# A change to a kernel

A Trainium2 kernel in Tile. Each change is traced through the code before it is run; then its result is given, and at the end why.

## The inputs

From the reference program:

~~~python
D_MODEL = 1024
BATCH = 1
SEQ = 256
DEPTH = 2
N_MIXERS = 2
N_NSA_LAYERS = (DEPTH + 1) // 2
N_DIFF_LAYERS = DEPTH // 2
HEAD_DIM = 64
ROPE_DIM = HEAD_DIM // 4
ROPE_THETA = 500000.0
NSA_HEADS = D_MODEL // HEAD_DIM
NSA_GROUPS = 4
NSA_HPG = NSA_HEADS // NSA_GROUPS
CMP_BLOCK = 32
CMP_STRIDE = 16
CMP_HIDDEN = 2 * HEAD_DIM
SEL_BLOCK = 64
SEL_TOPK = 16
WINDOW = 512
NSA_Q_CHUNK = 64
NSA_Q_W = NSA_HEADS * HEAD_DIM
NSA_KV_W = NSA_GROUPS * HEAD_DIM
NSA_IN = NSA_Q_W + 6 * NSA_KV_W + 3 * NSA_HEADS
DIFF_HEADS = D_MODEL // (2 * HEAD_DIM)
DIFF_V_DIM = 2 * HEAD_DIM
DIFF_W = DIFF_HEADS * 2 * HEAD_DIM
DIFF_IN = 3 * DIFF_W
ATT_BLOCK = 128
D_FF = 4 * D_MODEL
EPS = 1e-6
NEG_INF = -1e30
SEL_FORCE = 1e6
kernel_name = "hybrid_nsa_diffattn_adaln_trunk"
~~~

The reference program's inputs, by name, type and shape:

~~~text
x: float32 [1, 256, 1024]
c: float32 [1, 1024]
positions: int32 [1, 256]
ln_mix_g: float32 [2, 1024]
ln_mlp_g: float32 [2, 1024]
w_ada: float32 [2, 1024, 6144]
b_ada: float32 [2, 6144]
w_mlp_in: float32 [2, 1024, 4096]
w_mlp_out: float32 [2, 4096, 1024]
nsa_w_in: float32 [1, 1024, 2608]
nsa_b_gate: float32 [1, 48]
nsa_q_gain: float32 [1, 64]
nsa_k_gain: float32 [1, 3, 64]
nsa_pe_k: float32 [1, 32, 64]
nsa_w_ck1: float32 [1, 2048, 128]
nsa_w_ck2: float32 [1, 128, 64]
nsa_pe_v: float32 [1, 32, 64]
nsa_w_cv1: float32 [1, 2048, 128]
nsa_w_cv2: float32 [1, 128, 64]
nsa_w_out: float32 [1, 1024, 1024]
diff_w_in: float32 [1, 1024, 3072]
diff_q_gain: float32 [1, 64]
diff_k_gain: float32 [1, 64]
diff_lq1: float32 [1, 64]
diff_lk1: float32 [1, 64]
diff_lq2: float32 [1, 64]
diff_lk2: float32 [1, 64]
diff_subln_g: float32 [1, 128]
diff_w_out: float32 [1, 1024, 1024]
~~~

## The kernel

This version passes the check below. Parts that the changes do not touch are left out, as marked.

~~~python
import math
from contextlib import ExitStack
import concourse.bass as bass
import concourse.tile as tile
from concourse import mybir
from concourse._compat import with_exitstack
F32 = mybir.dt.float32
F32R = mybir.dt.float32r
I32 = mybir.dt.int32
AF = mybir.ActivationFunctionType
ALU = mybir.AluOpType
AX = mybir.AxisListType
PSUM = bass.MemoryType.PSUM
P = 128
D = 1024
KT = D // P
S = 256
DFF = 4096
EPS = 1e-6
NEG = -1e30
LAM_INIT = 0.8 - 0.6 * math.exp(-0.3 * 1)
RND = 12582912.0
INV2PI = 0.15915494309189535
PI2 = (6.28125, 0.0019350051879882812, 3.0199157663446334e-07)
HALF_PI = 1.5707963267948966
@with_exitstack
def body(ctx: ExitStack, tc: tile.TileContext, a):
    nc = tc.nc
    vec, act, pool, pe = nc.vector, nc.scalar, nc.gpsimd, nc.tensor
    cp = ctx.enter_context(tc.tile_pool(name="cp", bufs=1))
    wp = ctx.enter_context(tc.tile_pool(name="wp", bufs=1))
    tp = ctx.enter_context(tc.tile_pool(name="tp", bufs=1))
    ap_ = ctx.enter_context(tc.tile_pool(name="ap", bufs=1))
    sp = ctx.enter_context(tc.tile_pool(name="sp", bufs=1))
    pp = ctx.enter_context(tc.tile_pool(name="pp", bufs=1, space=PSUM))
    def bank(tag="tr"):
        return pp.tile([P, 512], F32, name=tag, tag=tag, bufs={"acc": 4, "sc": 2, "tr": 2}[tag])
    def tmp():
        return tp.tile([P, 512], F32, name="t", tag="t", bufs=8)
    def w4(name, dt=F32):
        return wp.tile([P, 1024], dt, name=name, tag="w", bufs=31)
    def q4():
        return w4("q4").rearrange("p (i s) -> p i s", i=4)
    def z4():
        return w4("z4", F32R).rearrange("p (i s) -> p i s", i=4)
    def small(shape, name, bufs=3, dt=F32):
        return sp.tile(shape, dt, name=name, tag=name, bufs=bufs)
    def split(h, l, src):
        act.copy(h, src)
        vec.tensor_tensor(l, src, h.bitcast(F32), op=ALU.subtract)
    def mm3(out, x, w, start, stop):
        pe.matmul(out, x[0], w[0], start=start, stop=False, skip_group_check=True)
        pe.matmul(out, x[0], w[1], start=False, stop=False, skip_group_check=True)
        pe.matmul(out, x[1], w[0], start=False, stop=stop, skip_group_check=True)
    look, ahead_dma = [3], [16]
    items, units = [], []
    pos = {"dma": 0, "unit": 0}
    def k2(r):
        return r.rearrange("p (k n) -> p k n", k=2)
    def k4(r):
        return r.rearrange("p (k n) -> p k n", k=4)
    def whole(r):
        return r
    def plan(*srcs, n=1024):
        items.append(srcs)
        units.append(("w", len(items) - 1, n))
        return len(units) - 1
    def plan_ada(l, c0, fin):
        st = {}
        for k in range(KT):
            items.append([(whole, a["w_ada"][l, k * P : (k + 1) * P, c0 : c0 + 1024])])
            units.append(("a", len(items) - 1, st, k, fin))
    def plan_ada_pe(src, fin):
        for j in range(4):
            items.append(src(j))
        units.append(("p", len(items) - 4, fin))
    def plan_first(j):
        def src(i):
            w = a["w_ada"][0, 256 * i : 256 * i + 256].rearrange("(k p) n -> p k n", p=P)
            return [((lambda r, e=e: k2(r)[:, :, 256 * e : 256 * e + 256]), w[:, :, c0 : c0 + 256])
                    for e, c0 in enumerate((256 * j, D + 256 * j))]
        def fin(acc):
            cs = ada_cols_pe(acc)
            set_shift(0, 0, 2 * j, cs[:, 0:2])
            set_scale(0, 0, 2 * j, cs[:, 2:4])
        plan_ada_pe(src, fin)
    done = {}
    raws = {}
    def issue(n):
        while pos["dma"] < min(len(items), n):
            i = pos["dma"]
            pos["dma"] += 1
            raws[i] = w4("wr")
            for f, src in items[i]:
                nc.sync.dma_start(f(raws[i]), src)
# ... lines 96 to 133 left out
    def done_to(u, hold=None):
        while pos["unit"] <= u:
            do_unit(hold)
    def use(u):
        ahead = 0
        for v in range(u, len(units)):
            if units[v][0] == "w":
                ahead += 1
                if ahead > look[0] - 1:
                    break
            done_to(v)
        h, l = done.pop(u)
        return lambda c, w: (h[:, c : c + w], l[:, c : c + w])
    def weave(side, fill):
        for n in side:
            for _ in range(n or 0):
                next(fill, None)
        for _ in fill:
            pass
    def chain(*gens):
        for g in gens:
            yield from g
    ident = cp.tile([P, P], F32, name="ident")
    consts = cp.tile([P, 384 + 8 + 34 + 8], F32, name="consts")
# ... lines 158 to 162 left out
    NR = 44
# ... lines 164 to 167 left out
    xt = cp.tile([P, 2, D], F32, name="xt")
# ... lines 169 to 182 left out
    nhalf = cp.tile([P, 1], F32, name="nhalf")
    vec.memset(nhalf, -0.5)
    onesP = cp.tile([P, P], F32, name="onesP")
    vec.memset(onesP, 1.0)
    vec.memset(rows, 0.0)
    condz = cp.tile([P, 8, 32], F32, name="condz")
# ... lines 189 to 191 left out
    def rsqrt_mean(ss, w, shape, name):
        m, r, t = (small(shape, name + c) for c in "mrt")
        vec.tensor_scalar(m, ss, 1.0 / w, EPS, op0=ALU.mult, op1=ALU.add)
        act.activation(t, m, AF.Ln)
        act.activation(r, t, AF.Exp, scale=-0.5)
        vec.tensor_tensor(t, r, r, op=ALU.mult)
        vec.tensor_tensor(t, t, m, op=ALU.mult)
        vec.tensor_scalar(t, t, -0.5, 1.5, op0=ALU.mult, op1=ALU.add)
        vec.tensor_tensor(r, r, t, op=ALU.mult)
        return r
# ... lines 202 to 205 left out
    cex = small([P, 8], "cex", 1)
    act.activation(cex, ccol, AF.Exp, scale=-1.0)
    vec.tensor_scalar(cex, cex, 1.0, None, op0=ALU.add)
    vec.reciprocal(cex, cex)
    cond = cp.tile([P, 8], F32, name="cond")
    vec.tensor_tensor(cond, ccol, cex, op=ALU.mult)
    vec.tensor_copy(condz[:, :, 0], cond)
    modA, modB = {}, {}
    for l in range(2):
        for m in range(2):
            modA[l, m] = cp.tile([P, 8], F32, name=f"mA{l}{m}")
            modB[l, m] = cp.tile([P, 8], F32, name=f"mB{l}{m}")
    gates_row = {}
    def ada_cols_pe(acc):
        bk = bank()
        for b in range(4):
            pe.transpose(bk[:, b * P : (b + 1) * P], acc[:, b * P : (b + 1) * P], ident)
        cs = small([P, 8], "acs", 2)[:, 0:4]
        vec.reduce_sum(cs, bk.rearrange("p (b r s) -> p b r s", b=4, s=32)[:, :, :, 0], axis=AX.X)
        return cs
    def ada_cols(acc):
        bk = bank()
        for c in range(4):
            pe.matmul(bk[32 * c : 32 * c + 32, 0:256], onesP[:, 0:32], acc[:, 256 * c : 256 * c + 256], start=True,
                      stop=True, skip_group_check=True, tile_position=(0, 32 * c))
        row = tmp()[:, 0:256]
        act.copy(row, bk[:, 0:256])
        bk = bank()
# ... lines 234 to 239 left out
    def set_shift(l, m, k0, cs):
        n = cs.shape[1]
        b0 = 48 * l + 24 * m + k0
        vec.tensor_tensor(modB[l, m][:, k0 : k0 + n], cs, bcol[:, b0 : b0 + n], op=ALU.add)
    def set_scale(l, m, k0, cs):
        n = cs.shape[1]
        b0 = 48 * l + 24 * m + 8 + k0
        c0 = 96 + 16 * m + 8 * l + k0
        A = modA[l, m][:, k0 : k0 + n]
        vec.tensor_tensor(A, cs, bcol[:, b0 : b0 + n], op=ALU.add)
        vec.scalar_tensor_tensor(A, A, 1.0, bcol[:, c0 : c0 + n], op0=ALU.add, op1=ALU.mult)
    def fin_shift(l, m):
        return lambda acc: set_shift(l, m, 0, ada_cols(acc))
    def fin_scale(l, m):
        return lambda acc: set_scale(l, m, 0, ada_cols(acc))
    def gate_bias(l, m):
        g = cp.tile([P, D], F32, name="g", tag="g", bufs=1)
        c0 = (2 + 3 * m) * D
        nc.gpsimd.dma_start(g, a["b_ada"][l : l + 1, c0 : c0 + D].to_broadcast([P, D]))
        return g
    def gate_half(g, n, acc):
        bk = bank()
        pe.matmul(bk, onesP, acc, start=True, stop=True)
        ns = slice(n * 512, (n + 1) * 512)
        vec.tensor_tensor(g[:, ns], bk, g[:, ns], op=ALU.add)
    def fin_gate(l, m):
        def f(acc):
            g = gate_bias(l, m)
            for n in range(2):
                gate_half(g, n, acc[:, n * 512 : (n + 1) * 512])
            gates_row[l, m] = g
        return f
    def plan_part_pe(l, m, j):
        g = {}
        def src(n):
            c0 = (3 * m + j) * D + 512 * n
            return lambda i: [(k2, a["w_ada"][l, 256 * i : 256 * i + 256, c0 : c0 + 512]
                               .rearrange("(k p) n -> p k n", p=P))]
        def fin(n):
            def f(acc):
                if j < 2:
                    (set_shift, set_scale)[j](l, m, 4 * n, ada_cols_pe(acc))
                    return
                if n == 0:
                    g[0] = gate_bias(l, m)
                gate_half(g[0], n, acc)
                gates_row[l, m] = g[0]
            return f
        return [lambda n=n: plan_ada_pe(src(n), fin(n)) for n in range(2)]
    def plan_part(l, m, j):
        fin = (fin_shift(l, m), fin_scale(l, m), fin_gate(l, m))[j]
        plan_ada(l, (3 * m + j) * D, fin)
    w_in = a["nsa_w_in"].rearrange("o (k p) n -> p (o k) n", p=P)
    w_dif = a["diff_w_in"].rearrange("o (k p) n -> p (o k) n", p=P)
    w_no = a["nsa_w_out"].rearrange("o (f h i d) n -> (o f) h d i n", f=2, h=2, i=4)
    w_do = a["diff_w_out"].rearrange("o (f i p) n -> p (o f) i n", f=2, i=4)
    def plan_rows(src3, c0, parts=((), (), (), ())):
        us = []
        for i in range(4):
            us.append(plan((k2, src3[:, 2 * i : 2 * i + 2, c0 : c0 + 512])))
            for q in parts[i]:
                q()
        return us
    def plan_nsa_out(f, n):
        return [plan(*[((lambda r, h=h: k2(r[64 * h : 64 * h + 64])), w_no[f, h, :, 2 * e : 2 * e + 2, n * 512 : (n + 1) * 512])
                       for h in range(2)]) for e in range(2)]
    def plan_diff_out(f, n):
        return [plan((k2, w_do[:, f, 2 * e : 2 * e + 2, n * 512 : (n + 1) * 512])) for e in range(2)]
    U = {}
    for k in range(KT):
        if k == 0:
            plan_first(0)
            U["first", 0] = len(units) - 1
        U["kv", k] = [plan((lambda r, n=n: r[:, 0:n], w_in[:, k, c0 : c0 + n]), n=n)
                      for c0, n in ((1024, 1024), (2048, 560))]
        if k in (1, 3, 5):
            plan_first((k + 1) // 2)
            U["first", (k + 1) // 2] = len(units) - 1
    U["q", 0] = plan_rows(w_in, 0)
    g1, h2, c2 = (plan_part_pe(0, m, j) for m, j in ((0, 2), (1, 0), (1, 1)))
    U["q", 1] = plan_rows(w_in, 512, ((), g1[0:1], (), g1[1:2]))
    U["o", 0] = plan_nsa_out(0, 0)
    h2[0]()
    h2[1]()
    U["o", 0] += plan_nsa_out(0, 1)
    c2[0]()
    c2[1]()
    U["o", 1] = plan_nsa_out(1, 0) + plan_nsa_out(1, 1)
    def plan_mlp(l, extra):
        w1 = a["w_mlp_in"][l].rearrange("(k p) n -> p k n", p=P)
        w2 = a["w_mlp_out"][l].rearrange("(f p) n -> p f n", p=P)
        NB = DFF // 512
        def up(b):
            for f2 in range(2):
                c0 = b * 512 + f2 * 256
                U["up", l, b, f2] = [plan((k4, w1[:, 4 * e : 4 * e + 4, c0 : c0 + 256])) for e in range(2)]
        def down(b):
            for n in range(2):
                U["dn", l, b, n] = [plan((k2, w2[:, 4 * b + 2 * e : 4 * b + 2 * e + 2, n * 512 : (n + 1) * 512]))
                                    for e in range(2)]
        up(0)
        for b in range(1, NB):
            up(b)
            if extra and b > 1:
                plan_part(*extra.pop(0))
            down(b - 1)
        down(NB - 1)
    plan_mlp(0, [(0, 1, 2), (1, 0, 0), (1, 0, 1), (1, 1, 0)])
    g1, c2 = (plan_part_pe(1, m, j) for m, j in ((0, 2), (1, 1)))
    fills = {1: g1, 2: c2}
    for j, nm in enumerate(("k", "q", "v", "k", "q", "v")):
        c0 = {"q": 0, "k": 1024, "v": 2048}[nm] + 512 * (j // 3)
        U["d" + nm, j // 3] = plan_rows(w_dif, c0, ((), fills[j][0:1], (), fills[j][1:2]) if j in fills else [()] * 4)
    for f in range(2):
        U["do", f] = plan_diff_out(f, 0) + plan_diff_out(f, 1)
    plan_mlp(1, [(1, 1, 2)])
    def sum_sq(t, n, ss):
        act.activation(tmp(), xt[:, t, n * 512 : (n + 1) * 512], AF.Square, accum_out=ss[:, 0, n : n + 1])
        if n == 0:
            vec.tensor_scalar(ss[:, 1, 0:1], ss[:, 0, 0:1], 1.0 / D, EPS, op0=ALU.mult, op1=ALU.add)
        else:
            vec.scalar_tensor_tensor(ss[:, 1, 1:2], ss[:, 0, 1:2], 1.0 / D, ss[:, 1, 0:1], op0=ALU.mult, op1=ALU.add)
    pows = []
    def norm_rows(t, ss):
        r = small([P, 1], "lnr")
        pows.append(pool.tensor_tensor(r, ss[:, 1, 1:2], nhalf, op=ALU.pow))
        xh = [tmp(), tmp()]
        vec.tensor_scalar(xh[0], xt[:, t, 0:512], r, None, op0=ALU.mult)
        act.mul(xh[1], xt[:, t, 512:1024], r)
        return xh
    bcol = cp.tile([P, P], F32, name="bcol")
    hh = ap_.tile([P, KT, S], F32R, name="hh", tag="hh")
    hl = ap_.tile([P, KT, S], F32R, name="hl", tag="hl")
    hf4 = [w4("hf").rearrange("p (k s) -> p k s", k=4) for _ in range(2)]
    issue(8)
    sss = [small([P, 2, 2], "lnss") for _ in range(2)]
    for t in range(2):
        for n in range(2):
            sum_sq(t, n, sss[t])
# ... lines 379 to 406 left out
    gbg = cp.tile([P, 128], F32, name="gbg")
    for c0, src in ((0, a["nsa_q_gain"][:, 0:16]), (16, a["nsa_k_gain"][0, 1:2, 0:16]), (32, a["nsa_k_gain"][0, 2:3, 0:16]),
                    (48, a["diff_q_gain"][:, 0:16]), (64, a["diff_k_gain"][:, 0:16]), (80, a["nsa_b_gate"])):
        n = src.shape[1]
        nc.gpsimd.dma_start(gbg[:, c0 : c0 + n], src.to_broadcast([P, n]))
    for j, n in enumerate(("diff_lq1", "diff_lq2", "diff_lk1", "diff_lk2")):
        nc.gpsimd.dma_start(rows[40 + j : 41 + j, 0:64], a[n])
    b_kc, b_vc, b_ks = bank("acc"), bank("acc"), bank("acc")
    b_m = [bank("acc"), bank("sc")]
    b_v = [bank("sc"), bank("tr")]
    def modulate(k):
        hk = hf4[k // 4][:, k % 4]
        i = act.activation(hk, hk, AF.Identity, scale=modA[0, 0][:, k : k + 1], bias=modB[0, 0][:, k : k + 1])
        split(hh[:, k], hl[:, k], hk)
        return i
    def kv_products(k):
        wu = [done.pop(u) for u in U["kv", k]]
        def w_(c, n):
            return tuple(z[:, c % 1024 : c % 1024 + n] for z in wu[c // 1024])
        st, sp_ = k == 0, k == KT - 1
        x_ = hh[:, k], hl[:, k]
        for bk, c0 in ((b_kc, 0), (b_vc, 256)):
            for m in range(2):
                mm3(bk[:, m * S : (m + 1) * S], w_(c0 + m * P, P), x_, st and m == 0, sp_)
        yield
        for t in range(2):
            ts = slice(t * P, (t + 1) * P)
            x_ = hh[:, k, ts], hl[:, k, ts]
            mm3(b_ks[:, t * 256 : t * 256 + 256], x_, w_(512, 256), st and t == 0, sp_)
            mm3(b_m[t][:, 0:256], x_, w_(768, 256), st, sp_)
            mm3(b_m[t][:, 256:512], x_, w_(1024, 256), False, sp_)
            mm3(b_v[t][:, 0:304], x_, w_(1280, 304), st, sp_)
        yield
    def rotary():
        ang = small([P, 2, 8], "ang", 1)
# ... lines 442 to 444 left out
        vec.tensor_scalar(kk, ang, INV2PI, RND, op0=ALU.mult, op1=ALU.add)
        vec.tensor_scalar(kk, kk, RND, None, op0=ALU.subtract)
# ... lines 447 to 450 left out
        vec.tensor_tensor(aab, aab, ang, op=ALU.max)
        vec.tensor_scalar(aab, aab, -1.0, HALF_PI, op0=ALU.mult, op1=ALU.add)
        trig = cp.tile([P, 2, 2, 8], F32, name="trig")
# ... lines 454 to 457 left out
    def tables():
        cols = cp.tile([P, NR], F32, name="cols")
# ... lines 460 to 468 left out
        grot = cp.tile([P, 5], F32, name="grot")
        vec.tensor_copy(grot[:, 0:1], cols[:, 33:34])
        vec.tensor_copy(grot[:, 1:5], cols[:, 35:39])
        vec.memset(grot[0:16, :], 1.0)
        vec.memset(grot[64:80, :], 1.0)
        csg = cp.tile([P, 5, 2, 2, 2, 8], F32, name="csg")
        for j in range(5):
            vec.tensor_tensor(csg[:, j].rearrange("p c t r f -> p (c t) r f"),
                              trig.rearrange("p c t f -> p (c t) f")[:, :, None, :].to_broadcast([P, 4, 2, 8]),
                              gr[:, j].rearrange("p (r f) -> p r f", r=2)[:, None].to_broadcast([P, 4, 2, 8]), op=ALU.mult)
        return cols, bg, pe2, gq_full, gk0, subg, grot, csg
    held = []
    done_to(U["first", 0], held)
    done_to(U["kv", 0][0], held)
    while held:
# ... lines 484 to 487 left out
    for k in range(KT):
        g = kv_products(k)
        if k % 2 == 0:
# ... lines 491 to 493 left out
            if k == 4:
                cols, bg, pe2, gq_full, gk0, subg, grot, csg = tables()
            next(g)
            next(g)
            if k < 6:
                done_to(U["first", k // 2 + 1], held)
        elif k < 7:
            next(g)
            held.pop()()
            next(g)
            modulate(k + 1)
            done_to(U["kv", k + 1][-1])
            modulate(k + 2)
        else:
            done_to(U["q", 0][1])
            next(g)
            next(g)
    startup.close()
    ctx.enter_context(tc.issue_after(ld_i.ins))
    def rope(q, j, t, nh):
        q2 = q[:, :, 0:16].rearrange("p h (r f) -> p h r f", r=2)
        A = small([P, 8, 2, 8], "ropeA", 1)[:, 0:nh]
        B = small([P, 8, 2, 8], "ropeB", 1)[:, 0:nh]
        for o, cs in ((A, 0), (B, 1)):
            vec.tensor_tensor(o, q2, csg[:, j, cs, t][:, None, :, :].to_broadcast([P, nh, 2, 8]), op=ALU.mult)
        vec.tensor_tensor(q[:, :, 0:8], A[:, :, 0], B[:, :, 1], op=ALU.subtract)
        vec.tensor_tensor(q[:, :, 8:16], A[:, :, 1], B[:, :, 0], op=ALU.add)
    def head_norms(blocks, j, nh, finish, perm=False, plain=None, fill=1):
        n = nh * 64
        rs, qs = [], []
        for b in blocks:
            sq = tmp()[:, 0:n]
            act.activation(sq, b, AF.Square)
            ss = small([P, 8], "hns")[:, 0:nh]
            vec.reduce_sum(ss, sq.rearrange("p (h d) -> p h d", d=64), axis=AX.X)
            rs.append(rsqrt_mean(ss, 64, [P, nh], f"hn{nh}"))
        yield fill
        for b, r in zip(blocks, rs):
            q = small([P, 512], "qn", 2)[:, 0:n]
            qh, src = (z.rearrange("p (h d) -> p h d", d=64) for z in (q, b))
            if perm:
                for h in range(2):
                    vec.tensor_tensor(qh.rearrange("p (i h) d -> p h i d", h=2)[:, h], src[:, 4 * h : 4 * h + 4],
                                      r[:, 4 * h : 4 * h + 4, None].to_broadcast([P, 4, 64]), op=ALU.mult)
            else:
                vec.tensor_tensor(qh, src, r[:, :, None].to_broadcast([P, nh, 64]), op=ALU.mult)
            qs.append(q)
        yield fill
        if plain is not None:
            for t, q in enumerate(qs):
                bk = bank()
                for i in range(n // P):
                    pe.transpose(bk[:, i * P : (i + 1) * P], q[:, i * P : (i + 1) * P], ident)
                plain(t, bk)
        for t, q in enumerate(qs):
            rope(q.rearrange("p (h d) -> p h d", d=64), j, t, nh)
        yield fill
        for t, q in enumerate(qs):
            bk = bank()
            for i in range(n // P):
                pe.transpose(bk[:, i * P : (i + 1) * P], q[:, i * P : (i + 1) * P], ident)
            finish(t, bk)
    def new_kz():
        k = w4("kz").rearrange("p (g h s) -> p g h s", g=2, h=2)
        for h in range(2):
            pool.memset(k[64 * (1 - h) : 64 * (1 - h) + 64, :, h], 0.0)
        return k
    def to_kz(j, kzs):
        def f(t, bk):
            for i, k in enumerate(kzs):
                for h in range(2):
                    ps_ = slice(64 * h, 64 * h + 64)
                    vec.tensor_scalar(k[ps_, :, h, t * P : (t + 1) * P],
                                      bk[ps_, 2 * i * P : (2 * i + 2) * P].rearrange("p (g s) -> p g s", g=2),
                                      grot[ps_, j : j + 1], None, op0=ALU.mult)
        return f
    def to_q4(dst, gain):
        def f(t, bk):
            act.activation(dst[:, :, t * P : (t + 1) * P], bk.rearrange("p (i s) -> p i s", i=4), AF.Copy, scale=gain)
        return f
    def proj_first(us):
        bks = [bank("acc") for _ in range(2)]
        ws = [use(u) for u in us]
        for t in range(2):
            ts = slice(t * P, (t + 1) * P)
            for k in range(KT):
                mm3(bks[t], (hh[:, k, ts], hl[:, k, ts]), ws[k // 2](k % 2 * 512, 512), k == 0, k == KT - 1)
        return bks
    def proj_rows(us):
        bks = [bank("acc") for _ in range(2)]
        def steps():
            for e, u in enumerate(us):
                w = use(u)
                for k2 in range(2):
                    k = 2 * e + k2
                    for t in range(2):
                        ts = slice(t * P, (t + 1) * P)
                        mm3(bks[t], (hh[:, k, ts], hl[:, k, ts]), w(k2 * 512, 512), k == 0, k == KT - 1)
                yield
        return bks, steps()
    kz = [new_kz() for _ in range(2)]
    vt = [w4("vt") for _ in range(2)]
    vcp = [v[:, 512:1024].rearrange("p (g i d) -> p g i d", g=2, i=4) for v in vt]
    gates = cp.tile([P, 2, 16, 3], F32, name="gates")
    gcmp = cp.tile([P, 2, 16], F32, name="gcmp")
    kcbd = cp.tile([P, 2, 2, 16], F32, name="kcbd")
    pool.memset(kcbd, 0.0)
    kc2 = []
    for bk in (b_kc, b_vc):
        c2 = tmp().rearrange("p (g j) -> p g j", g=4)
        for gp in range(2):
            for h in range(2):
                for par in range(2):
                    src = bk[64 * h : 64 * h + 64, gp * S : gp * S + S].rearrange("p (j r) -> p r j", r=2)[:, par]
                    (act.copy if par else vec.tensor_copy)(c2[64 * par : 64 * par + 64, 2 * gp + h], src)
        kc2.append(c2)
    for br in range(2):
        for t in range(2):
            vps = b_m[t][:, 0:256] if br == 0 else b_v[t][:, 0:256]
            act.copy(vt[t][:, 256 * br : 256 * br + 256], vps)
    def kv_post():
        yield from head_norms([b_ks[:, 0:256], b_ks[:, 256:512]], 1, 4, to_kz(1, kz[0:1]))
        yield from head_norms([b_m[0][:, 256:512], b_m[1][:, 256:512]], 2, 4, to_kz(2, kz[1:2]))
        for t in range(2):
            gz = small([P, 48], "gz", 2)
            vec.tensor_tensor(gz, b_v[t][:, 256:304], bg, op=ALU.add)
            act.activation(gz, gz, AF.Exp, scale=-1.0)
            vec.tensor_scalar(gz, gz, 1.0, None, op0=ALU.add)
            vec.reciprocal(gates[:, t].rearrange("p h j -> p (h j)"), gz)
            vec.tensor_scalar(gcmp[:, t], gates[:, t, :, 0], rowm[:, t : t + 1], None, op0=ALU.mult)
        yield 0
    def compress():
        hb = bank()
        for kv in range(2):
            z = w4("z").rearrange("p (m g c) -> p m g c", m=16, g=4)
            pool.memset(z[:, :, :, 15], 0.0)
            for mh in range(2):
                for g in range(4):
                    vec.tensor_tensor(z[:, 8 * mh : 8 * mh + 8, g, 0:15],
                                      kc2[kv][:, g, 8 * mh : 8 * mh + 120].rearrange("p (c m) -> p m c", m=8),
                                      pe2[kv][:, 8 * mh : 8 * mh + 8][:, :, None].to_broadcast([P, 8, 15]), op=ALU.add)
            zs.append(z)
            yield 0
        for m in range(16):
            for kv in range(2):
                pe.matmul(hb[64 * kv : 64 * kv + 64, 0:P], zs[kv][:, m].rearrange("p g c -> p (g c)"),
                          w1c[2 * kv + m // 8][:, m % 8], start=m == 0, stop=m == 15, skip_group_check=True)
        he = small([P, P], "he", 1)
        act.activation(he, hb[:, 0:P], AF.Exp, scale=-1.0)
        vec.tensor_scalar(he, he, 1.0, None, op0=ALU.add)
        vec.reciprocal(he, he)
        vec.tensor_tensor(he, hb[:, 0:P], he, op=ALU.mult)
        yield 1
        tb = bank()
        pe.transpose(tb[:, 0:P], he, ident)
# ... lines 649 to 651 left out
        vec.tensor_copy(hidv, tb[:, 64:P].rearrange("p (q c) -> p q c", q=2)[:, :, None, :].to_broadcast([P, 2, 4, 32]))
        yield 1
        kb = bank()
        for h in range(2):
            pe.matmul(kb[64 * h : 64 * h + 64, 0:32], w2c[0], hid.rearrange("p (gp h) c -> p h gp c", h=2)[:, h],
                      start=True, stop=True, skip_group_check=True)
        sq = small([P, 32], "csq", 1)
        act.activation(sq, kb[:, 0:32], AF.Square)
        for gp in range(2):
            vb = bank()
            pe.matmul(vb[:, 0:64], hidv[:, gp].rearrange("p i c -> p (i c)"), w2c[1], start=True, stop=True)
            vec.tensor_tensor(vt[gp][:, 512:1024].rearrange("p (e d) -> p e d", e=8),
                              vb[:, 0:64][:, None, :].to_broadcast([P, 8, 64]),
                              own[:, :, None].to_broadcast([P, 8, 64]), op=ALU.mult)
        yield 1
        sb = bank()
        pe.matmul(sb[:, 0:32], bdones, sq, start=True, stop=True)
        rr = rsqrt_mean(sb[:, 0:32], 64, [P, 32], "cr")
        for h in range(2):
            ps_ = slice(64 * h, 64 * h + 64)
            vec.scalar_tensor_tensor(kcbd[ps_, :, h, :], kb[ps_, 0:32].rearrange("p (g c) -> p g c", g=2),
                                     gk0[ps_], rr[ps_].rearrange("p (g c) -> p g c", g=2), op0=ALU.mult, op1=ALU.mult)
        yield 0
    zs = []
    w1c, w2c = [], []
# ... lines 677 to 685 left out
    def cmp_branch(hf, qC):
        bk = bank()
        for i in range(4):
            pe.matmul(bk[32 * i : 32 * i + 32, 0:256], kcbd[:, hf].rearrange("p h c -> p (h c)"), qC[:, i], start=True,
                      stop=True, skip_group_check=True, tile_position=(0, 32 * i))
        sT = tmp()[:, 0:256]
        act.copy(sT, bk[:, 0:256])
        bk = bank()
        for t in range(2):
            pe.transpose(bk[:, t * P : (t + 1) * P], sT[:, t * P : (t + 1) * P], ident)
        sc = tmp()[:, 0:256].rearrange("p (t e c) -> p t e c", t=2, e=8)
        bv = bk[:, 0:256].rearrange("p (t e c) -> p t e c", t=2, e=8)
        mx = small([P, 2, 8], "cmx", 2)
        for t in range(2):
            vec.tensor_tensor(sc[:, t], bv[:, t], mcmp[:, t][:, None, :].to_broadcast([P, 8, 16]), op=ALU.add)
        vec.reduce_max(mx, sc, axis=AX.X)
        vec.tensor_tensor(sc, sc, mx[:, :, :, None].to_broadcast([P, 2, 8, 16]), op=ALU.subtract)
        act.activation(sc, sc, AF.Exp, scale=0.125)
        sm = small([P, 2, 8], "csm", 2)
        vec.reduce_sum(sm, sc, axis=AX.X)
        vec.reciprocal(sm, sm)
        gv = gcmp[:, :, 8 * hf : 8 * hf + 8].rearrange("p t (h i) -> p t i h", h=2)
        smv = sm.rearrange("p t (i h) -> p t i h", h=2)
        for t in range(2):
            vec.tensor_tensor(smv[:, t], smv[:, t], gv[:, t], op=ALU.mult)
        vec.tensor_tensor(sc, sc, sm[:, :, :, None].to_broadcast([P, 2, 8, 16]), op=ALU.mult)
        yield 1 - hf
        bk = bank()
        for t in range(2):
            pe.transpose(bk[:, t * P : (t + 1) * P], sc[:, t].rearrange("p e c -> p (e c)"), ident)
        pc = small([P, S], "pcT", 2)
        act.copy(pc, bk[:, 0:256])
        pcs[hf] = pc
    pcs = {}
    T2 = ((0, slice(0, 128)), (1, slice(128, 384)))
    def score_banks(q, k):
        p0, p1 = bank("sc"), bank("sc")
        pe.matmul(p0[:, 0:256], q[:, 0:P], k[:, :, 0:P], start=True, stop=True)
        pe.matmul(p1, q[:, P:S], k, start=True, stop=True)
        return p0, p1
    def mask_max(bks, pr, mx):
        for t, (bk, w, m) in enumerate(zip(bks, (P, S), (cmask[:, P:], cmask))):
            for h in range(2):
                vec.tensor_tensor_reduce(pr[:, h, T2[t][1]], bk[:, h * w : (h + 1) * w], m, 1.0, -3e38, ALU.add, ALU.max,
                                         mx(h, t))
    class Pair:
        def __init__(s, hf, i, qT):
            s.hf, s.i, s.qT = hf, i, qT
            s.mx, s.nb, s.sm = (small([P, 2, 2, 2], n) for n in ("mx", "nb", "sm"))
            s.pr = ap_.tile([P, 2, 2, 384], F32, name="pr", tag="pr", bufs=2)
            s.pts = {}
        def scores(s, br):
            mask_max(score_banks(s.qT[:, s.i], kz[br][:, s.hf]), s.pr[:, br],
                     lambda h, t: s.mx[:, br, h, t : t + 1])
            vec.tensor_scalar(s.nb[:, br], s.mx[:, br], -0.125, None, op0=ALU.mult)
        def exps(s, br):
            for h in range(2):
                for t, sl in T2:
                    act.activation(s.pr[:, br, h, sl], s.pr[:, br, h, sl], AF.Exp, scale=0.125,
                                   bias=s.nb[:, br, h, t : t + 1], accum_out=s.sm[:, br, h, t : t + 1])
        def norms(s, br):
            vec.reciprocal(s.sm[:, br], s.sm[:, br])
            a0 = 8 * s.hf + s.i
            vec.tensor_tensor(s.sm[:, br], s.sm[:, br],
                              gates[:, :, a0 : a0 + 5 : 4, 1 + br].rearrange("p t h -> p h t"), op=ALU.mult)
        def scale(s, br, h):
            for t, sl in T2:
                vec.tensor_scalar(s.pr[:, br, h, sl], s.pr[:, br, h, sl], s.sm[:, br, h, t : t + 1], None, op0=ALU.mult)
        def trans(s, br, h):
            tb = bank()
            for e in range(3):
                pe.transpose(tb[:, e * P : (e + 1) * P], s.pr[:, br, h, e * P : (e + 1) * P], ident)
            pt = small([P, 384], "pT", 4)
            act.copy(pt, tb[:, 0:384])
            s.pts[br, h] = pt
        def values(s, oh, ol):
            ob = bank()
            g0 = 2 * s.hf
            for br in range(2):
                for h in range(2):
                    vs = slice(256 * br + 64 * (g0 + h), 256 * br + 64 * (g0 + h) + 64)
                    pe.matmul(ob[64 * h : 64 * h + 64, 0:256], vt[0][:, vs], s.pts[br, h][:, 0:256], start=br == 0,
                              stop=False, skip_group_check=True)
                for h in range(2):
                    vs = slice(256 * br + 64 * (g0 + h), 256 * br + 64 * (g0 + h) + 64)
                    pe.matmul(ob[64 * h : 64 * h + 64, P:S], vt[1][:, vs], s.pts[br, h][:, 256:384], start=False,
                              stop=False, skip_group_check=True)
            for h in range(2):
                pe.matmul(ob[64 * h : 64 * h + 64, 0:256], vcp[s.hf][:, h, s.i], pcs[s.hf], start=False, stop=True,
                          skip_group_check=True)
            split(oh[:, s.i], ol[:, s.i], ob[:, 0:256])
    def pairs(hf, qT, prev=None):
        for i in range(4):
            cur = Pair(hf, i, qT)
            cur.scores(0)
            yield 0
            if prev is not None:
                for h in range(2):
                    prev.scale(0, h)
                    prev.trans(0, h)
            cur.scores(1)
            cur.exps(0)
            yield 1 if hf == 0 or i > 0 else 0
            if prev is not None:
                for h in range(2):
                    prev.scale(1, h)
                    prev.trans(1, h)
                yield 0
                prev.values(*o4[prev.hf])
            cur.exps(1)
            cur.norms(0)
            cur.norms(1)
            prev = cur
        left.append(prev)
    def drain(prev):
        yield 1
        for br in range(2):
            for h in range(2):
                prev.scale(br, h)
                prev.trans(br, h)
        yield 1
        prev.values(*o4[prev.hf])
    left = []
    def out_proj(o, us0, us1, g, l, m):
        bks = [[bank("acc") for _ in range(2)] for _ in range(2)]
        def one(f, n, e, w, t):
            for i in (2 * e, 2 * e + 1):
                ts = slice(t * P, (t + 1) * P)
                mm3(bks[t][n], (o[f][0][:, i, ts], o[f][1][:, i, ts]), w((i - 2 * e) * 512, 512), f == 0 and i == 0,
                    f == 1 and i == 3)
        def first():
            for n in range(2):
                for e in range(2):
                    w = use(us0[2 * n + e])
                    for t in range(2):
                        one(0, n, e, w, t)
                    yield
        def second():
            ws = [use(u) for u in us1]
            for t in range(2):
                for n in range(2):
                    for e in range(2):
                        one(1, n, e, ws[2 * n + e], t)
                    yield t, n
        return bks, first(), second()
    def residual(t, n, bk, g):
        ns = slice(n * 512, (n + 1) * 512)
        y = tmp()
        vec.tensor_tensor(y, bk, g[:, ns], op=ALU.mult)
        vec.tensor_tensor(xt[:, t, ns], xt[:, t, ns], y, op=ALU.add)
    def prenorm(l, m, t, ss):
        xh = norm_rows(t, ss)
        ts = slice(t * P, (t + 1) * P)
        for q in range(2):
            bk = bank()
            for j in range(4):
                pe.transpose(bk[:, j * P : (j + 1) * P], xh[q][:, j * P : (j + 1) * P], ident)
            h4 = tmp().rearrange("p (j s) -> p j s", j=4)
            for j in range(4):
                k = 4 * q + j
                act.activation(h4[:, j], bk[:, j * P : (j + 1) * P], AF.Identity, scale=modA[l, m][:, k : k + 1],
                               bias=modB[l, m][:, k : k + 1])
            qs = slice(4 * q, 4 * q + 4)
            vec.tensor_copy(hh[:, qs, ts], h4)
            vec.tensor_tensor(hl[:, qs, ts], h4, hh[:, qs, ts].bitcast(F32), op=ALU.subtract)
    def sublayer_end(steps, bks, g, l, m):
        for t, n in steps:
            if n == 0:
                ss = small([P, 2, 2], "lnss")
            residual(t, n, bks[t][n], gates_row[g])
            sum_sq(t, n, ss)
            if n == 1:
                prenorm(l, m, t, ss)
    def mlp(l):
        NB = DFF // 512
        hid = {}
        acc = [[bank("acc") for _ in range(2)] for _ in range(2)]
        def relu2(bk):
            r = tmp()
            act.activation(r, bk, AF.Relu)
            s2 = tmp()
            act.activation(s2, r, AF.Square)
            return s2
        def up_first(zh, zl):
            ws = [[use(u) for u in U["up", l, 0, f2]] for f2 in range(2)]
            for t in range(2):
                ts = slice(t * P, (t + 1) * P)
# ... lines 873 to 882 left out
        def up(b):
            zh, zl = z4(), z4()
            if b:
                bks = [bank("sc") for _ in range(2)]
            if b == 0:
                up_first(zh, zl)
            else:
                for f2 in range(2):
                    for e, u in enumerate(U["up", l, b, f2]):
                        w = use(u)
                        for k4_ in range(4):
                            k = 4 * e + k4_
                            for f in range(2):
                                mm3(bks[f2][:, f * S : (f + 1) * S], w(k4_ * 256 + f * P, P), (hh[:, k], hl[:, k]),
                                    k == 0 and f == 0, k == KT - 1)
                    fs = slice(2 * f2, 2 * f2 + 2)
                    split(zh[:, fs].rearrange("p f s -> p (f s)"), zl[:, fs].rearrange("p f s -> p (f s)"),
                          relu2(bks[f2]))
            hid[b] = (zh, zl)
        def down_part(b, zs, t, n, e, w):
            ts = slice(t * P, (t + 1) * P)
            for f in (2 * e, 2 * e + 1):
                mm3(acc[t][n], (zs[0][:, f, ts], zs[1][:, f, ts]), w((f - 2 * e) * 512, 512), b == 0 and f == 0,
                    b == NB - 1 and f == 3)
        def down(b):
            zs = hid.pop(b)
            for n in range(2):
                for e, u in enumerate(U["dn", l, b, n]):
                    w = use(u)
                    for t in range(2):
                        down_part(b, zs, t, n, e, w)
        def last():
            zs = hid.pop(NB - 1)
            ws = [[use(u) for u in U["dn", l, NB - 1, n]] for n in range(2)]
            for t in range(2):
                for n in range(2):
                    for e in range(2):
                        down_part(NB - 1, zs, t, n, e, ws[n][e])
                    yield t, n
        look[0], ahead_dma[0] = 6, 14
        up(0)
        for b in range(1, NB):
            up(b)
            down(b - 1)
        return acc, last()
    look[0], ahead_dma[0] = 4, 10
    bq0, g0 = proj_rows(U["q", 0])
    weave(chain(kv_post(), compress()), g0)
    o4 = [(z4(), z4()) for _ in range(2)]
    bq1, g1 = proj_rows(U["q", 1])
    qT0, qC0 = q4(), q4()
    weave(chain(head_norms(bq0, 0, 8, to_q4(qT0, grot[:, 0:1]), True, to_q4(qC0, gq_full)), cmp_branch(0, qC0),
                pairs(0, qT0)), g1)
    qT1, qC1 = q4(), q4()
    bks, first, second = out_proj(o4, U["o", 0], U["o", 1], None, 0, 1)
    weave(chain(head_norms(bq1, 0, 8, to_q4(qT1, grot[:, 0:1]), True, to_q4(qC1, gq_full), 0), cmp_branch(1, qC1),
                pairs(1, qT1, left.pop()), (x for _ in range(1) for x in drain(left.pop()))), first)
    sublayer_end(second, bks, (0, 0), 0, 1)
    acc, last = mlp(0)
    sublayer_end(last, acc, (0, 1), 1, 0)
    look[0], ahead_dma[0] = 5, 10
    o4 = [(z4(), z4()) for _ in range(2)]
    lp = small([64, 2], "lp", 1)
    vec.tensor_tensor(lp, cols[0:64, 40:42], cols[0:64, 42:44], op=ALU.mult)
    lps = bank()
    pe.matmul(lps[:, 0:2], onesP[0:64, :], lp, start=True, stop=True)
    le = small([P, 2], "le", 1)
    act.activation(le, lps[:, 0:2], AF.Exp)
    nlam = cp.tile([P, 1], F32, name="nlam")
    vec.tensor_tensor(nlam, le[:, 0:1], le[:, 1:2], op=ALU.subtract)
    vec.tensor_scalar(nlam, nlam, LAM_INIT, -1.0, op0=ALU.add, op1=ALU.mult)
    class Head:
        def __init__(s, h, qT):
            s.h, s.i, s.qT = h, h % 4, qT
            s.mx, s.nb, s.sm = (small([P, 2, 2], n) for n in ("dmx", "dnb", "dsm"))
            s.pr = ap_.tile([P, 2, 2, 384], F32, name="pr", tag="pr", bufs=2)[:, 0]
        def scores(s):
            mask_max(score_banks(s.qT[:, s.i], kz[s.h // 2][:, s.h % 2]), s.pr, lambda c, t: s.mx[:, t, c : c + 1])
            vec.tensor_scalar(s.nb, s.mx, -0.125, None, op0=ALU.mult)
        def exps(s):
            for c in range(2):
                for t, sl in T2:
                    act.activation(s.pr[:, c, sl], s.pr[:, c, sl], AF.Exp, scale=0.125, bias=s.nb[:, t, c : c + 1],
                                   accum_out=s.sm[:, t, c : c + 1])
        def combine(s):
            vec.reciprocal(s.sm, s.sm)
            vec.tensor_scalar(s.sm[:, :, 1], s.sm[:, :, 1], nlam, None, op0=ALU.mult)
            for t, sl in T2:
                vec.tensor_scalar(s.pr[:, 0, sl], s.pr[:, 0, sl], s.sm[:, t, 0:1], None, op0=ALU.mult)
                vec.scalar_tensor_tensor(s.pr[:, 0, sl], s.pr[:, 1, sl], s.sm[:, t, 1:2], s.pr[:, 0, sl],
                                         op0=ALU.mult, op1=ALU.add)
        def trans(s):
            tb = bank()
            for e in range(3):
                pe.transpose(tb[:, e * P : (e + 1) * P], s.pr[:, 0, e * P : (e + 1) * P], ident)
            s.pt = small([P, 384], "pT", 4)
            act.copy(s.pt, tb[:, 0:384])
        def values(s):
            ob = bank()
            hs = slice(s.h * P, (s.h + 1) * P)
            pe.matmul(ob[:, 0:P], s.pt[:, 0:P], vt[0][:, hs], start=True, stop=True)
            pe.matmul(ob[:, P:S], s.pt[:, P : 2 * P], vt[0][:, hs], start=True, stop=False)
            pe.matmul(ob[:, P:S], s.pt[:, 2 * P : 3 * P], vt[1][:, hs], start=False, stop=True)
            sq = tmp()[:, 0:P]
            ss = small([P, 2], "dss")
            for t in range(2):
                act.activation(sq, ob[:, t * P : (t + 1) * P], AF.Square, accum_out=ss[:, t : t + 1])
            r = rsqrt_mean(ss, 128, [P, 2], "dn")
            s.on = small([P, 512], "qn", 2)[:, 0:256].rearrange("p (t d) -> p t d", t=2)
            for t in range(2):
                vec.tensor_scalar(s.on[:, t], ob[:, t * P : (t + 1) * P], r[:, t : t + 1], None, op0=ALU.mult)
        def finish(s):
            bk = bank()
            for t in range(2):
                pe.transpose(bk[:, t * P : (t + 1) * P], s.on[:, t], ident)
            oh, ol = (z[:, s.i] for z in o4[s.h // 4])
            act.activation(oh, bk[:, 0:256], AF.Copy, scale=subg)
            vec.scalar_tensor_tensor(ol, bk[:, 0:256], subg, oh.bitcast(F32), op0=ALU.mult, op1=ALU.subtract)
    def heads(hs, qT, fill):
        live = []
        for h in list(hs) + [None] * 3:
            live.insert(0, Head(h, qT) if h is not None else None)
            del live[4:]
            c = live + [None] * (4 - len(live))
            if c[0]:
                c[0].scores()
            if c[1]:
                c[1].combine()
                c[1].trans()
            if c[0]:
                c[0].exps()
            yield fill
            if c[3]:
                c[3].finish()
            if c[2]:
                c[2].values()
    def v_evac(j, bks):
        for t in range(2):
            act.copy(vt[t][:, 512 * j : 512 * j + 512], bks[t])
        yield 0
    kz = [new_kz() for _ in range(4)]
    vt = [w4("vt") for _ in range(2)]
    bk0 = proj_first(U["dk", 0])
    bq0, gq = proj_rows(U["dq", 0])
    weave(head_norms(bk0, 4, 8, to_kz(4, kz[0:2])), gq)
    bv0, gv = proj_rows(U["dv", 0])
    qT0 = q4()
    weave(head_norms(bq0, 3, 8, to_q4(qT0, grot[:, 3:4])), gv)
    bk1, gk = proj_rows(U["dk", 1])
    weave(v_evac(0, bv0), gk)
    bq1, gq = proj_rows(U["dq", 1])
    bq1s = bq1
    weave(chain(head_norms(bk1, 4, 8, to_kz(4, kz[2:4])), heads(range(0, 2), qT0, 1)), gq)
    bv1, gv = proj_rows(U["dv", 1])
    qT1 = q4()
    weave(chain(head_norms(bq1, 3, 8, to_q4(qT1, grot[:, 3:4])), heads(range(2, 4), qT0, 1)), gv)
    bks, first, second = out_proj(o4, U["do", 0], U["do", 1], None, 1, 1)
    weave(chain(v_evac(1, bv1), heads(range(4, 8), qT1, 1)), first)
    sublayer_end(second, bks, (1, 0), 1, 1)
    acc, last = mlp(1)
    ov = a["out"].rearrange("o (t p) d -> p (o t) d", p=P)
    for t, n in last:
        residual(t, n, acc[t][n], gates_row[1, 1])
        ns = slice(n * 512, (n + 1) * 512)
        nc.sync.dma_start(ov[:, t, ns], xt[:, t, ns])
def shape_constants():
    import numpy as np
    c = np.zeros((P, 512 + 8 + 34 + 8), np.float32)
    c[:, 0:128] = np.eye(P)
    p = np.arange(P)
    c[:, 256:384] = np.where(p[None, :] <= p[:, None], 0.0, NEG)
    c[:, 384:512] = (p[None, :] // 64) == (p[:, None] // 64)
    c[:, 512:520] = np.float32(500000.0) ** (-np.arange(0, 16, 2, dtype=np.float32) / np.float32(16))
    for t in range(2):
        tok = t * P + p
        for j in range(16):
            ok = (16 * j + 31 <= tok) & (j < 15)
            c[:, 520 + 16 * t + j] = np.where(ok, 0.0, NEG)
        c[:, 552 + t] = tok >= 31
    for e in range(8):
        c[:, 554 + e] = (p // 32 == e % 4) & (p // 16 % 2 == e // 4)
    return c
_INS = ['x', 'c', 'positions', 'ln_mix_g', 'ln_mlp_g', 'w_ada', 'b_ada', 'w_mlp_in', 'w_mlp_out', 'nsa_w_in',
# ... lines 1066 to 1068 left out
def kernel(**inputs):
    import numpy as np
    import concourse.bacc as bacc
    from concourse.bass_utils import run_bass_kernel_spmd
    nc = bacc.Bacc("TRN2", target_bir_lowering=False, num_devices=1)
    arrays, args = {}, {}
    def add(name, arr):
        arrays[f"in_{name}_dram"] = arr
        args[name] = nc.dram_tensor(f"in_{name}_dram", arr.shape, mybir.dt.from_np(arr.dtype),
                                    kind="ExternalInput").ap()
# ... lines 1079 to 1081 left out
    args["out"] = nc.dram_tensor("out_0_dram", (1, S, D), F32, kind="ExternalOutput").ap()
# ... lines 1083 to 1087 left out
~~~

## The check

Each version is built for the chip and then run in the instruction-level simulator with its race detector on. The run must end, and the outputs must be finite and agree with the reference within bounds. A version can fail by a data race, a semaphore race, a deadlock, NaN or inf, wrong values, a read of memory that it has not written, or a refusal by the build. The simulator fills memory that was never written with NaN and refuses most reads of bytes that still belong to an earlier tile. Tile gives a tile its slot at its first write; tiles of one tag take their slots in the order in which the code first writes them, while other ready work may be reordered; a deadlock over slots is found when the kernel is built.

## Change 1, to the kernel above

~~~diff
--- before.py
+++ after.py
@@ -563,9 +563,9 @@
             for i, k in enumerate(kzs):
                 for h in range(2):
                     ps_ = slice(64 * h, 64 * h + 64)
-                    vec.tensor_scalar(k[ps_, :, h, t * P : (t + 1) * P],
-                                      bk[ps_, 2 * i * P : (2 * i + 2) * P].rearrange("p (g s) -> p g s", g=2),
-                                      grot[ps_, j : j + 1], None, op0=ALU.mult)
+                    act.activation(k[ps_, :, h, t * P : (t + 1) * P],
+                                   bk[ps_, 2 * i * P : (2 * i + 2) * P].rearrange("p (g s) -> p g s", g=2), AF.Copy,
+                                   scale=grot[ps_, j : j + 1])
         return f
     def to_q4(dst, gain):
         def f(t, bk):
@@ -998,10 +998,10 @@
             oh, ol = (z[:, s.i] for z in o4[s.h // 4])
             act.activation(oh, bk[:, 0:256], AF.Copy, scale=subg)
             vec.scalar_tensor_tensor(ol, bk[:, 0:256], subg, oh.bitcast(F32), op0=ALU.mult, op1=ALU.subtract)
-    def heads(hs, qT, fill):
+    def heads(qTs):
         live = []
-        for h in list(hs) + [None] * 3:
-            live.insert(0, Head(h, qT) if h is not None else None)
+        for h in list(range(8)) + [None] * 3:
+            live.insert(0, Head(h, qTs[h // 4]) if h is not None else None)
             del live[4:]
             c = live + [None] * (4 - len(live))
             if c[0]:
@@ -1011,11 +1011,16 @@
                 c[1].trans()
             if c[0]:
                 c[0].exps()
-            yield fill
+            yield 1
             if c[3]:
                 c[3].finish()
             if c[2]:
                 c[2].values()
+    def take(g, n):
+        for _ in range(n):
+            f = next(g, None)
+            if f is not None:
+                yield f
     def v_evac(j, bks):
         for t in range(2):
             act.copy(vt[t][:, 512 * j : 512 * j + 512], bks[t])
@@ -1028,16 +1033,17 @@
     bv0, gv = proj_rows(U["dv", 0])
     qT0 = q4()
     weave(head_norms(bq0, 3, 8, to_q4(qT0, grot[:, 3:4])), gv)
+    qTs = [qT0]
+    hd = heads(qTs)
     bk1, gk = proj_rows(U["dk", 1])
-    weave(v_evac(0, bv0), gk)
+    weave(chain(v_evac(0, bv0), take(hd, 1)), gk)
     bq1, gq = proj_rows(U["dq", 1])
-    bq1s = bq1
-    weave(chain(head_norms(bk1, 4, 8, to_kz(4, kz[2:4])), heads(range(0, 2), qT0, 1)), gq)
+    weave(chain(head_norms(bk1, 4, 8, to_kz(4, kz[2:4])), take(hd, 2)), gq)
     bv1, gv = proj_rows(U["dv", 1])
-    qT1 = q4()
-    weave(chain(head_norms(bq1, 3, 8, to_q4(qT1, grot[:, 3:4])), heads(range(2, 4), qT0, 1)), gv)
+    qTs.append(q4())
+    weave(chain(head_norms(bq1, 3, 8, to_q4(qTs[1], grot[:, 3:4])), take(hd, 1)), gv)
     bks, first, second = out_proj(o4, U["do", 0], U["do", 1], None, 1, 1)
-    weave(chain(v_evac(1, bv1), heads(range(4, 8), qT1, 1)), first)
+    weave(chain(v_evac(1, bv1), take(hd, 9)), first)
     sublayer_end(second, bks, (1, 0), 1, 1)
     acc, last = mlp(1)
     ov = a["out"].rearrange("o (t p) d -> p (o t) d", p=P)
~~~

### Trace

1. The diff, hunk by hunk.
 - `to_kz`: the PSUM read of `bk`, with its per-partition multiply into `kz`, moves from `vec.tensor_scalar` to `act.activation(..., AF.Copy, scale=grot[...])`. It touches "tr" banks, `kz` ("w" tag) and `grot`.
 - `heads`: one generator now covers heads 0..7 plus three trailing `None`, with queries from `qTs[h // 4]`, and yields 1 each trip.
 - `take(g, n)`: new; it pulls at most n yields from a generator.
 - Schedule: `hd` is pulled 1, 2, 1 and 9 times in the weaves over `gk`, `gq`, `gv` and `first`. `qT1` becomes `qTs[1]`. `bq1s` is dropped.

2. `to_kz` operands. ScalarE can read PSUM and write SBUF, and the Trainium skill's ScalarE page gives scale as an immediate or a `[128,1]` per-partition pointer operand. Source, scale and destination all use `ps_`, so partitions start at 0 or 64 together. Shapes are [64, 2, 128] on both sides. `grot[:, 0:5]` is filled in `tables()`, before any `to_kz` call. The half of `kz` that `to_kz` does not write is zeroed by `pool.memset` in `new_kz`. The product is the same one, so this hunk closes.

3. Generator mechanics. Trip h of `heads` does: insert, `c[0].scores()`, `c[1].combine()` and `trans()`, `c[0].exps()`, `yield 1`, and only after the yield `c[3].finish()` and `c[2].values()`. There are 11 trips, so 11 yields. `take` totals 1 + 2 + 1 + 9 = 13 pulls. The last weave needs 7 yields plus one pull that runs trip 10's tail (`finish` of head 7); that eighth pull returns `None`. All eight heads are therefore completed, and nothing is left unrun at the end.

4. Inputs per trip. Trip 0 runs in the `gk` weave: `kz[0]` was filled by the earlier `to_kz(4, kz[0:2])`, and `qT0` by the `to_q4` weave over the first `gv`. Trips 1 and 2 run in the `gq` weave, after the head_norms that fills `kz[2:4]`. Trip 3 runs in the second `gv` weave and reads `kz[1]` and `qT0`. Trip 4 is the first to use `qTs[1]`; it runs in the last weave, after `qTs.append(q4())` and the head_norms that writes it. All are written first in code order.

5. Do the values see `vt` written? Head 0's `values` is in trip 2's tail, run by the fourth pull, after `v_evac(0, bv0)`. Heads 4..7 read columns 512..1023, written by `v_evac(1, bv1)`, which is first in the last chain. Closed.

6. Small tags held across paused trips. "qn" has 2 slots, shared with `head_norms`. At the head_norms over `bq1`, `hd` stands at trip 2's yield; no `values` has run (trip 1's tail has `c[2]` None), so no `s.on` is held. After it, `s.on` of head 0 is made by pull 4 and read by pull 5 before the next is made. "pT" has 4 slots, with at most two held at that pause, for heads 0 and 1. "pr" has 2 slots: trip h writes it and trip h+1 reads it last, so heads h and h+1 hold both slots. The next write, by head h+2, comes after head h's `trans`. Closed.

7. Accumulator banks. `bv0` is evacuated in the `gk` weave, `bk1` is read by head_norms, and `bq1` likewise; the four banks of the last `out_proj` take slots from `bq1` and then `bv1`, whose `v_evac` is traced before the first step of `first`. Heads use only "sc" and "tr". No new holding is visible.

8. Who writes `o4[0]` before `first` reads it? `first` is the fill of the last weave. Its step 1 (n=0, e=0) runs `one(0, 0, 0, w, t)`, which reads `o[f][0][:, i, ts]` and `o[f][1][:, i, ts]` for i = 0 and 1, that is `o4[0]` rows of heads 0 and 1. Step 2 (n=0, e=1) reads i = 2 and 3. The writer is `finish`: `oh, ol = (z[:, s.i] for z in o4[s.h // 4])`. In the version before, `heads(range(2, 4), qT0, 1)` ran to its end in the `gv` weave, so heads 0..3 were all finished before `first` began.

9. The same count by hand in the new version.
 - Pulls 1 to 4 end at the yields of trips 0, 1, 2, 3. Tails 0, 1 and 2 have run, and none has a `c[3]`: at trip 2 `live` is [2, 1, 0], padded with None. No `finish` has run when the last weave starts.
 - `v_evac` yields 0, so no fill.
 - Pull 5: trip 3's tail has `live` = [3, 2, 1, 0], so `finish` of head 0 and `values` of head 1; then trip 4 up to its yield. That yield is 1, so `next(fill)` runs step 1 of `first`.
 - Step 1 needs i = 0 (written just above) and i = 1. Head 1's `finish` sits in trip 4's tail, after this yield. It has not been issued.
 - Pull 6: `finish` of head 1, then trip 5's yield runs step 2, which needs i = 2 and 3. Heads 2 and 3 finish in trip 5's and trip 6's tails. Neither has been issued.

10. Could dependency tracking move the read behind the later write? Tile builds its edges from the access order in the code. The matmul on `o4[0][...][:, 1, ts]` comes first, so the later `finish` of head 1 becomes a write after a read and waits for the matmul. The read therefore always precedes the write.

11. What lies in those bytes? `o4` is two pairs of `z4()` tiles, tag "w", 31 slots. Its tiles get their slots at head 0's `finish`, which writes only the i = 0 quarter, 256 of 1024 columns. The i = 1 quarter is untouched under this tile; the slot was used earlier by weight tiles or the like, or else holds NaN. Nothing between clears it. The order of first writes in "w" stays plain (`oh` then `ol`), and this later start of `o4[0]` holds slots for less time than before, so no new slot cycle shows.

12. Weighing. The certain fault is the first step of `first` in the last weave, reading head 1's quarter of `o4[0]` before `finish` of head 1 has written it, on every schedule; step 2 repeats it for heads 2 and 3. The simulator should stop at that read, before any wrong number reaches an output. The ScalarE `to_kz`, the pulls of `take`, and the shared tags close. The forecast is a read of memory that was never written or still belongs to an earlier tile.

Verdict before the run: it reads memory that it has not written, or goes out of bounds (chance of passing: 3 in 100).

### Result

The version read memory that it had not written, or went out of bounds.

~~~text
RuntimeError: Attempt to read data for sbuf tensor z4_4378 (id: 727) accessed memory that's potentially conflicting with
  - wl_4982 (line 41, id: 858)
~~~

## Trying a fix

Steps 8, 9 and 11 found this: `z4_4378` (id 727) is an `o4[0]` tile, read before `finish` wrote those columns; `wl_4982` (id 858, its line 41) is the earlier "w" tile still owning them. Fills must wait for heads 1 and 3, so trips 4 and 6 should yield 0.

~~~diff
--- before.py
+++ after.py
@@ -1012,5 +1012,5 @@
             if c[0]:
                 c[0].exps()
-            yield 1
+            yield 0 if h in (4, 6) else 1
             if c[3]:
                 c[3].finish()
~~~

Trip 4's tail finishes head 1 before trip 5's yield runs step 1; trip 6's tail finishes head 3 before trip 7's yield runs step 2. Trips 8 and 9 run the other two steps. The new risk is slots in "w": the later fills meet fewer live `kz` tiles, and `o4[1]` still starts only in trip 7's tail. The printed first-layer weave already holds its fill back until `prev.values`. A hidden second fault remains the main doubt. Chance of passing: 88 in 100.

The patched version passed the check.

The run confirms the moved fills: step 1 at trip 5's yield, step 2 at trip 7's, each the earliest that its `finish` allows, steps 3 and 4 at trips 8 and 9. This cures the fault: trips 4 and 6 advance no fill, and trips 8 and 9 do so instead; it was not run on a chip. The message does not say which `z4` tile it means; that it is one of `o4[0]` follows from the pull count and from the patch, which moves only steps that read `o4[0]`. Line 41 is the `return` of `w4`, so `wl_4982` is a "w" tile, though the line that names it is left out.

## Why change 1 failed

A read traced before the write that should feed it takes the slot's old bytes: the tracked order keeps that write after the read. The rule comes from the code's order, and the message bears it out. Before the change, `heads(range(2, 4), qT0, 1)` ran to its end before the weave over `first`, so `o4[0]` was whole. A chip would be harmed too (not run): stale bytes would enter the `mm3` sums.

The trace in hindsight. The forecast was right, by the real cause: step 9's pull count decided it, and it holds on recounting. Step 11 is false in "Its tiles get their slots at head 0's `finish`", said of both pairs: only the `o4[0]` pair does; the `o4[1]` pair is first written by head 4's `finish`. The message settles step 11's doubt between an earlier tile's bytes and NaN: the bytes belonged to an earlier tile. Step 12 rightly repeats the fault for heads 2 and 3; the patched version had to hold back the second step as well as the first.

To carry over. When the yields of a pipelined generator advance a fill, count which trailing stages have been issued at each such yield, and compare them with what the fill's step there reads.
